# A change to a kernel

A Trainium2 kernel in raw Bass. Each change is traced through the code before it is run; then its result is given, and at the end why.

## The inputs

From the reference program:

~~~python
D_MODEL = 2048
BATCH = 1
SEQ = 256
DEPTH = 1
N_Q_HEADS = 16
N_KV_HEADS = 4
Q_GROUP = N_Q_HEADS // N_KV_HEADS
HEAD_DIM = 128
WINDOW = 128
BLOCK = 128
ATTN_WIDTH = N_Q_HEADS * HEAD_DIM
KV_WIDTH = N_KV_HEADS * HEAD_DIM
SSM_WIDTH = D_MODEL // 2
SSM_GROUP = 16
SSM_GROUPS = SSM_WIDTH // SSM_GROUP
SSM_STATE = 64
DT_MIN = 1e-3
DT_MAX = 1e-1
PEER_HEADS = 8
N_KEYS = 128
N_EXPERTS = N_KEYS * N_KEYS
PEER_QDIM = 256
PEER_HALF = PEER_QDIM // 2
PEER_TOPK = 16
PEER_TOKEN_BLOCK = 128
RMS_EPS = 1e-6
IN_WIDTH = ATTN_WIDTH + 2 * KV_WIDTH + SSM_WIDTH + 2 * D_MODEL
IN_SPLITS = (ATTN_WIDTH, ATTN_WIDTH + KV_WIDTH, ATTN_WIDTH + 2 * KV_WIDTH,
             ATTN_WIDTH + 2 * KV_WIDTH + SSM_WIDTH,
             ATTN_WIDTH + 2 * KV_WIDTH + SSM_WIDTH + D_MODEL)
DEPTH_2 = 2
N_MIXERS = 2
N_LAYERS_A = (DEPTH_2 + 1) // 2
N_LAYERS_B = DEPTH_2 // 2
DSA_PATTERNS = ((128, 1), (512, 4), (2048, 16))
DSA_GROUPS = len(DSA_PATTERNS)
DSA_HEADS = 16
DSA_HEAD_DIM = 128
def setup_inputs(seed=0):
    out = dict(first_inputs(seed))
    for name, value in second_inputs(seed + 1).items():
        if name != "x":
            out[name + "_2"] = value
    return out
def setup_inputs(seed=0):
    import zlib
    import numpy as np
    out = dict(_drawn_inputs(seed))
    spreads = {}
    factors = {'mix_norm_g': 4.53,
     'q_norm_g': 8.0,
     'k_norm_g': 8.0,
     'attn_sink': 5.259,
     'ssm_a_re': 8.0,
     'ssm_b_re': 3.217,
     'ssm_b_im': 3.179,
     'ssm_c_re': 3.21,
     'ssm_c_im': 3.207,
     'ffn_norm_g': 3.057,
     'mla_q_norm_2': 8.0,
     'mla_kv_norm_2': 8.0,
     'ln_g_2': 3.99,
     'ln_b_2': 3.876}
    for name, (base, spread) in spreads.items():
        noise = np.random.default_rng([zlib.crc32(name.encode()), seed]).standard_normal(out[name].shape)
        drawn = base * np.exp(spread * noise) if base else spread * noise
        out[name] = __import__('jax').numpy.asarray(drawn.astype(out[name].dtype))
    for name, factor in factors.items():
        out[name] = (out[name] * factor).astype(out[name].dtype)
    return out
~~~

## The kernel

This version passes the check below. Parts that the changes do not touch are left out, as marked.

~~~python
from contextlib import ExitStack
import numpy as np
import concourse.bass as bass
from concourse import mybir
F32 = mybir.dt.float32
F32R = mybir.dt.float32r
I32 = mybir.dt.int32
U32 = mybir.dt.uint32
ALU = mybir.AluOpType
ACT = mybir.ActivationFunctionType
AX_X = mybir.AxisListType.X
ds = bass.ds
P = 128
SEQ = 256
NT = SEQ // P
D = 2048
KT = D // P
NC = 512
PK = 2
PARTS = KT // PK
RING = 4
HEADS = 16
HD = 128
QUAD = NC // HD
# ... lines 25 to 28 left out
SSM_C = 16
# ... lines 30 to 33 left out
CHUNKS = SEQ // CHUNK
POWERS = CHUNK + 1
PADDED = POWERS + 1
SSM_COLS = CHUNK * 2 * SSM_C
# ... lines 38 to 40 left out
NKEYS = 128
# ... lines 42 to 44 left out
QR = 512
# ... lines 46 to 66 left out
ROWS = 4
NVEC = 42
# ... lines 69 to 73 left out
        at, n = CONST[name]
# ... lines 75 to 90 left out
def after(n, lead=0):
    return n + 1 + lead
W_U, W_G, W_K, W_V, W_Q, W_GLU, W_O, W_OUT, W_PQ = 0, 2, 10, 11, 12, 16, 20, 24, 28
W_DSA = 32
# ... lines 95 to 102 stand in the diff
X_IN, X_U, X_B = 0, (8, 10), tuple(12 + B_TURNS * k for k in range(SSM_KT))
X_K = 16 + B_TURNS * (SSM_KT - 1)
X_Q, X_MER, X_H2, X_PQ = X_K + 2, X_K + 10, X_K + 18, X_K + 26
X_DSA_IN = X_PQ + 3 * 4
# ... lines 107 to 110 left out
FULL = (NC,) * PARTS
L_YS, L_AO, L_DO, L_MO = 0, 4, 12, 20
R_IN, R_MER, R_H2, R_DSA, R_MLA, R_CQ = 0, 8, 16, 24, 32, 40
H_A, H_D, H_M = 0, HEADS, 2 * HEADS
S_A, S_D, S_M = 0, HEADS, HEADS + NG * HEADS
A_GLU, A_O, A_OUT = PARTS * (W_GLU - W_V), PARTS * (W_O - W_V), PARTS * (W_OUT - W_V)
A_END = A_OUT + PARTS * 4
# ... lines 118 to 141 left out
def a_place(u):
    return (u + PARTS // 2) % PARTS
# ... lines 144 to 162 left out
PAIR_SLABS = 5
# ... lines 164 to 173 left out
    cols = []
# ... lines 175 to 178 left out
        for kind, which in PAIR_ORDER:
# ... lines 180 to 193 left out
UQ_W = 2 * (HD + ROPE_B)
# ... lines 195 to 222 left out
        at = M_PART["z", i, PARTS - 1] + 2
# ... lines 224 to 246 left out
    at = 0
# ... lines 248 to 264 left out
        self.tensor, self.at, self.end = tensor, start, end
    def take(self, *shape):
        n = int(np.prod(shape))
        v = self.tensor[:, self.at:self.at + n]
        self.at += n
        assert self.at <= self.end, (self.at, self.end)
        if len(shape) > 1:
            names = " ".join("abcde"[:len(shape)])
            v = v.rearrange(f"p ({names}) -> p {names}", **dict(zip("abcde", shape)))
        return v
def program(nc, I, out, table, stream, wide, narrow, latent, early, matrices):
    ctx = ExitStack()
    with ctx:
        WIDTH = 53208 - 2 * RING * PK * NC - 2 * KT * SEQ
        ROUNDED = WIDTH - 2 * (2 * QR // P) * SEQ - 2 * HEADS * SEQ
        with nc.sbuf_tensor("arena_below", [P, ROUNDED], F32):
            with nc.sbuf_tensor("arena_rounded", [P, WIDTH - ROUNDED], F32R) as same:
                pass
        arena = ctx.enter_context(nc.sbuf_tensor("arena", [P, WIDTH], F32))
        w_hi = ctx.enter_context(nc.sbuf_tensor("weights_high", [P, RING, PK, NC], F32R))
        w_lo = ctx.enter_context(nc.sbuf_tensor("weights_low", [P, RING, PK, NC], F32R))
        XH = ctx.enter_context(nc.sbuf_tensor("input_high", [P, KT, SEQ], F32R))
        XL = ctx.enter_context(nc.sbuf_tensor("input_low", [P, KT, SEQ], F32R))
        PS = ctx.enter_context(nc.psum_tensor("products", [P, 8, NC], F32))
        TURN_BANK, SCORE_BANK, P_BANK, O_BANK = 4, 4, 6, 7
        KEY_BANKS = (6, 0, 0, 0)
        def sem(name):
            return ctx.enter_context(nc.semaphore(name))
        cols = Columns(arena, 0, WIDTH)
        const = cols.take(N_CONST)
        ring = cols.take(RING, PK, NC)
        X = cols.take(NT, D)
        early_in = cols.take(NVEC + PAIRS)
        vec = early_in[:, 0:NVEC]
        small = Columns(arena, cols.at, cols.at + 170)
        eps_rms, eps_ln, half_pi = small.take(1), small.take(1), small.take(1)
        full_sq, full_root, full_inv = small.take(NT), small.take(NT), small.take(NT)
# ... lines 302 to 304 left out
        ln_stats = sinks.rearrange("p a h -> p (a h)").rearrange("p (t n s) -> p t n s", t=NT, n=4)
        ln_moments = head_sq[:, 0:2 * NT].rearrange("p (t a) -> p t a", a=2)
# ... lines 307 to 317 left out
        cols = Columns(arena, phase, WIDTH)
# ... lines 319 to 332 left out
        QT = cols.take(2, QUAD, SEQ)
        PA = cols.take(2, NT, SEQ)
# ... lines 335 to 337 left out
        cols = Columns(arena, shared, WIDTH)
        BP = cols.take(UNITS, 2, CHUNK, 2, SSM_C)
        BT = cols.take(2, UNITS, P)
# ... lines 341 to 354 left out
        in_x = Columns(X.rearrange("p t d -> p (t d)"), 0, NT * D)
        bc = in_x.take(2, 2, 2, UNITS, SSM_C)
        taps_of = [bc[:, k].rearrange("p m r u c -> p (m r u c)").rearrange("p (q n) -> p q n", q=4) for k in range(2)]
        turn_t = in_x.take(4, UNITS, CHUNKS)
# ... lines 359 to 367 stand in the diff
        KK = cols.take(QUAD, NKEYS)
        key_scores = cols.take(NT, QUAD, NKEYS)
        key_left = cols.take(NT, QUAD, NKEYS)
        pairs = key_left.rearrange("p t h k -> p (t h k)").rearrange("p (m k) -> p m k", m=NT * 2)
        pairs_left = key_scores.rearrange("p t h k -> p (t h k)").rearrange("p (m k) -> p m k", m=NT * 2)
        top_v = cols.take(NT * QUAD, TOPK)
        top_i = cols.take(NT * QUAD, TOPK).bitcast(U32)
        top_f = cols.take(NT * QUAD, TOPK)
# ... lines 376 to 385 left out
        gates = cols.take(PEER_H // 2 * NT * 2, TOPK)
        acts = cols.take(2, TOPK)
# ... lines 388 to 393 stand in the diff
        causal = masks[:, NG * NT * SEQ:(NG + 1) * NT * SEQ].rearrange("p (t k) -> p t k", t=NT)
        norm = masks[:, (NG + 1) * NT * SEQ:]
# ... lines 396 to 404 left out
        QKD = cols.take(2, NG, 2, SEQ)
        VD = cols.take(2, NG, NT, HD)
        ZD = cols.take(2, SEQ)
        PD = cols.take(NT, NG * SEQ)
# ... lines 409 to 413 left out
        cols = Columns(arena, second, WIDTH)
        kpe_rows = cols.take(NT, 2, ROPE_B)
        KPE = cols.take(2, SEQ)
        QM, QPM, KM = cols.take(2, 2, SEQ), cols.take(2, SEQ), cols.take(2, 2, SEQ)
        qpe_rows = cols.take(2, NT, 2, ROPE_B)
        VM = cols.take(2, NT, 2, HD)
        PM = cols.take(2, NT, SEQ)
# ... lines 421 to 423 left out
        cols = Columns(arena, ROUNDED, WIDTH)
        CH, CL = cols.take(2 * QR // P, SEQ), cols.take(2 * QR // P, SEQ)
        ZM = cols.take(HEADS, SEQ)
        cols = Columns(same, 0, WIDTH - ROUNDED)
        CHR, CLR = cols.take(2 * QR // P, SEQ), cols.take(2 * QR // P, SEQ)
# ... lines 429 to 434 left out
        part_in = [sem(f"part_in{s}") for s in range(RING)]
        hi_made = sem("hi_made")
        lo_made = sem("lo_made")
        parts_used = sem("parts_used")
        turned_hi = sem("turned_hi")
        lhs_hi, lhs_lo = sem("lhs_hi"), sem("lhs_lo")
        evac = [sem("evac_even"), sem("evac_odd")]
        turn_ready = sem("turn_ready")
        turned = sem("turned")
# ... lines 444 to 446 left out
        roots = sem("roots")
        row_scales = sem("row_scales")
# ... lines 449 to 463 left out
        out_done = sem("out_done")
        gain_in, keys_in = sem("gain_in"), sem("keys_in")
# ... lines 466 to 471 stand in the diff
        weights_ready, diag_ready, sums_read = sem("weights_ready"), sem("diag_ready"), sem("sums_read")
        dots_ready, dots_gelu, x2_ready = sem("dots_ready"), sem("dots_gelu"), sem("x2_ready")
# ... lines 474 to 481 left out
        def fill(sp, w, lead, sources, parts=range(PARTS)):
            for u in parts:
                if PARTS * w + u >= RING:
                    sp.wait_ge(lo_made, PARTS * w + u - RING + 1 + PARTS * lead)
                sp.dma_start(ring[:, u % RING, :, 0:sources[u].shape[-1]], sources[u]).then_inc(part_in[u % RING], 16)
        def parts_of(weights, col, width=NC):
            v = weights.rearrange("(s k p) n -> s p k n", k=PK, p=P)
            return [v[s, :, :, ds(col, width)] for s in range(v.shape[0])]
        def bank(b):
            return 2 * (b % 2)
        def split_hi(act, w, lead, parts, widths=FULL):
            for u in parts:
                act.wait_ge(part_in[u % RING], 16 * (PARTS // RING * w + u // RING + 1) + 16 * (PARTS // RING) * lead)
                if PARTS * w + u >= RING:
                    act.wait_ge(parts_used, PARTS * w + u - RING + 1 + PARTS * lead)
                at = slice(0, widths[u])
                nc.scalar.activation(w_hi[:, u % RING, :, at], ring[:, u % RING, :, at], ACT.Copy).then_inc(hi_made, 1)
# ... lines 499 to 501 left out
        def split_lo(eng, ops, w, lead, parts, widths=FULL):
            for u in parts:
                eng.wait_ge(hi_made, PARTS * w + u + 1 + PARTS * lead)
                at = slice(0, widths[u])
                ops.tensor_tensor(w_lo[:, u % RING, :, at], ring[:, u % RING, :, at],
                                  w_hi[:, u % RING, :, at].bitcast(F32), op=ALU.subtract).then_inc(lo_made, 1)
        def lhs_split_hi(act, src, pairs, to=0):
            for u in pairs:
                nc.scalar.activation(XH[:, 2 * (to + u):2 * (to + u) + 2], src[:, 2 * u:2 * u + 2], ACT.Copy)\
                    .then_inc(lhs_hi, 1)
        def lhs_split_lo(dve, first, src, n_pairs, to=0):
            for u in range(n_pairs) if isinstance(n_pairs, int) else n_pairs:
                dve.wait_ge(lhs_hi, first + u + 1)
                at = slice(2 * (to + u), 2 * (to + u) + 2)
# ... lines 516 to 522 stand in the diff
                    continue
                if j == 0 and b >= 2:
                    pe.wait_ge(evac[b % 2], 2 * (b // 2) + b_lead)
                if need is not None:
                    pe.wait_ge(lhs_lo, need + j + 1)
                if turned_at is not None:
                    pe.wait_ge(turned, after(turned_at + j))
# ... lines 530 to 536 stand in the diff
                            mm = nc.tensor.matmul(PS[:, bank(b) + t, 0:width], x[:, x0 + n, at], y, start=n == 0 and m == 0,
                                                  stop=n == len(parts) * PK - 1 and m == 2)
                if NT - 1 in tiles:
                    mm.then_inc(parts_used, 1)
            return mm
        def made(eng, w, lead=0, part=PARTS - 1):
            eng.wait_ge(parts_used, PARTS * w + part + 1 + PARTS * lead)
        def moved(eng, b, lead=0):
            eng.wait_ge(evac[b % 2], 2 * (b // 2) + 2 + lead)
        def turn(pe, x, lead, blocks, need=None):
            if x >= 2:
                pe.wait_ge(turned, (x - 1 if need is None else need) + lead)
                if blocks[0].shape[1] != P:
                    pe.sem_inc(apart["pe"], 1)
            at = 0
            for b in blocks:
                k, n = b.shape
                nt = nc.tensor.transpose(PS[0:n, TURN_BANK + x % 2, at:at + k], b, ident[0:k, 0:k])
                at += k
            nt.then_inc(turn_ready, 1)
        def take_turn(act, x, lead, dst, gain=None):
            act.wait_ge(turn_ready, after(x, lead))
            b = TURN_BANK + x % 2
            for k in range(2):
# ... lines 561 to 571 stand in the diff
            if u % 2 == 0:
                pe.wait_ge(x_quarter_in[u // 2], 16)
            if u >= 4:
                pe.wait_ge(turned, after(X_IN + u - 4))
            for k in range(2):
                for t in range(NT):
                    at = (NT * k + t) * P
                    nt = nc.tensor.transpose(PS[:, start_bank(u), at:at + P], X[:, t, (2 * u + k) * P:(2 * u + k + 1) * P], ident)
            nt.then_inc(turn_ready, 1)
        def start_turn_hi(act, u):
            act.wait_ge(turn_ready, after(X_IN + u))
            for k in range(2):
                mv = nc.scalar.activation(XH[:, 2 * u + k], PS[:, start_bank(u), k * SEQ:(k + 1) * SEQ], ACT.Copy,
                                          scale=vec[:, 2 * u + k:2 * u + k + 1])
            mv.then_inc(turned_hi, 1)
        def start_turn_lo(dve, u):
            dve.wait_ge(turned_hi, R_IN + u + 1)
            for k in range(2):
                mv = nc.vector.scalar_tensor_tensor(out=XL[:, 2 * u + k], in0=PS[:, start_bank(u), k * SEQ:(k + 1) * SEQ],
# ... lines 591 to 608 left out
        def leave(act, dst, b, func):
            for t in range(NT):
                mv = nc.scalar.activation(dst[:, t], PS[:, bank(b) + t], func, scale=full_inv[:, t:t + 1])
            mv.then_inc(evac[b % 2], 2)
        def head_roots_of(act, b, w, w_lead, scr):
            made(act, w, w_lead)
            for t in range(NT):
                for h in range(QUAD):
                    nc.scalar.activation(scr[:, t, h * HD:(h + 1) * HD], PS[:, bank(b) + t, h * HD:(h + 1) * HD],
                                         ACT.Square, scale=full_inv[:, t:t + 1],
                                         accum_out=head_sq[:, t * QUAD + h:t * QUAD + h + 1])
            act.drain()
            nc.scalar.activation(head_root, head_sq, ACT.Sqrt, scale=1.0 / HD, bias=eps_rms).then_inc(head_roots, 1)
        def scale_heads(dve, b, n_use, lead, dst):
# ... lines 623 to 628 left out
            nc.vector.tensor_tensor(
# ... lines 630 to 632 left out
                op=ALU.mult).then_inc(evac[b % 2], 2)
        def o_bank(kind, h):
            return PS[:, O_BANK, (h % 2) * SEQ:(h % 2 + 1) * SEQ]
        A_TURN_BANK, A_SCORE_BANK = 4, 5
        def a_part(pe, a):
            slab, u = W_V + a // PARTS, a % PARTS
            if a < A_GLU:
                product(pe, slab - W_V + B_V, 0, slab, 0, range(PARTS), part_range=[u])
            elif a < A_O:
                b = B_GLU + 2 * (slab - W_GLU)
                if u < PARTS // 2:
                    product(pe, b, 0, slab, 0, range(0, PARTS // 2), L_YS, part_range=[u])
                else:
                    product(pe, b + 1, 0, slab, 0, range(PARTS // 2, PARTS), part_range=[u - PARTS // 2])
            else:
# ... lines 648 to 657 stand in the diff
                    pe.wait_ge(p_ready, after(H_A + h))
                    pe.wait_ge(pt_ready, 1 + h)
                    if h == 0:
# ... lines 661 to 665 left out
                if k == A_LAST:
                    i, col = h // QUAD, (h % 2) * SEQ
# ... lines 668 to 672 left out
                    for kk in range(NT):
                        mm = nc.tensor.matmul(PS[:, O_BANK, col:col + SEQ], v_rows[:, kk, i * HD:(i + 1) * HD],
                                              PTA[:, h % 2, kk * SEQ:(kk + 1) * SEQ], start=kk == 0, stop=kk == NT - 1)
                    mm.then_inc(pv_made, 1)
            for h, k in a_heads(a):
                if k == 0:
# ... lines 679 to 683 left out
                    for t in range(NT):
                        mm = nc.tensor.matmul(PS[:, A_SCORE_BANK, t * SEQ:(t + 1) * SEQ], QT[:, i % 2, c, t * P:(t + 1) * P],
                                              KTA[:, i], start=True, stop=True)
                    mm.then_inc(score_made, 1)
            j = a_turn(a)
            if j is not None:
# ... lines 690 to 692 left out
                pe.wait_ge(turned, after(X_K + j - 1))
# ... lines 694 to 697 left out
                nt.then_inc(turn_ready, 1)
            u = a_late_turn(a, A_OUT)
            if u is not None:
                pe.wait_ge(merged, 1 + u // 2 + 1)
                pe.wait_ge(score_read, 1 + HEADS)
# ... lines 703 to 712 stand in the diff
                    act.wait_ge(p_turned, 1 + after(h))
                    act.wait_ge(pv_made, 1 + max(h - 1, 0))
                    nc.scalar.activation(PTA[:, h % 2], PS[:, P_BANK], ACT.Copy).then_inc(pt_ready, 1)
                if k == A_LAST:
                    act.wait_ge(pv_made, 1 + after(h))
                    nc.scalar.activation(YT[:, h], o_bank("A", h), ACT.Copy).then_inc(o_read, 1)
            j = a_turn(a)
            if j is not None:
# ... lines 721 to 723 left out
                act.wait_ge(turn_ready, after(X_K + j))
                if i >= 2:
                    act.wait_ge(score_made, QUAD * (i - 1))
                nc.scalar.activation(dst[:, 2 * u:2 * u + 2], PS[:, A_TURN_BANK].rearrange("p (k t) -> p k t", k=2), ACT.Copy,
                                     scale=gain).then_inc(turned, 1)
            for h, k in a_heads(a):
                if k == 1:
                    act.wait_ge(bias_ready, after(H_A + h))
                    for t in range(NT):
                        nc.scalar.activation(sink_exp[:, h % 2, t:t + 1], sinks[:, 1, h:h + 1], ACT.Exp,
                                             bias=exp_bias[:, h % 2, t:t + 1])
                    for t in range(NT):
                        e = nc.scalar.activation(PA[:, h % 2, t], PA[:, h % 2, t], ACT.Exp, scale=SCALE_A,
                                                 bias=exp_bias[:, h % 2, t:t + 1], accum_out=exp_sum[:, h % 2, t:t + 1])
# ... lines 738 to 762 left out
            if 0 <= i < 4 and m == PARTS // 2:
                made(act, W_GLU + i, 0, PARTS // 2 - 1)
                wait_from(act, gated, i)
                nc.scalar.activation(gate_rows[:, 0], PS[:, bank(0):bank(0) + 2], ACT.Sigmoid).then_inc(evac[0], 2)
            u = a_late_turn(a, A_OUT)
            if u is not None:
                x, to = X_MER + u, 2 * a_place(u)
                made(act, W_O + 3, 0, u)
                act.wait_ge(turn_ready, after(x))
                for k in range(2):
                    mv = nc.scalar.activation(XH[:, to + k], PS[:, TURN_BANK + x % 2, k * SEQ:(k + 1) * SEQ], ACT.Copy)
# ... lines 774 to 790 stand in the diff
            i, m = divmod(a - 2 * PARTS, PARTS)
            for h, k in a_heads(a):
                if k == 1:
# ... lines 794 to 796 left out
                    nc.vector.reciprocal(exp_inv[:, h % 2], exp_sum[:, h % 2])
# ... lines 798 to 801 left out
            if 0 <= i < QUADS and m == 0:
                if i == 0:
                    ys_here(dve)
                if i >= 2:
                    dve.wait_ge(turn_ready, after(X_Q + 2 * (i - 2) + 1))
                scale_heads(dve, B_Q + i, 1, i, rows[:, i % 2])
            for h, k in a_heads(a):
                if k == 0:
                    dve.wait_ge(score_made, after(S_A + h))
                    dve.wait_ge(p_turned, 1 + max(h - 1, 0))
                    for t in range(NT):
                        mv = nc.vector.scalar_tensor_tensor(out=PA[:, h % 2, t], in0=dist[:, t], scalar=sinks[:, 0, h:h + 1],
# ... lines 814 to 842 left out
            if 1 <= i <= 4 and m == 0:
# ... lines 844 to 846 left out
                nc.vector.tensor_tensor(gate_rows[:, 0], PS[:, bank(b):bank(b) + 2], GA[:, :, at], op=ALU.mult)\
                    .then_inc(evac[b % 2], 2)
# ... lines 849 to 851 left out
            if u is not None:
                x, to = X_MER + u, 2 * a_place(u)
                dve.wait_ge(turned_hi, R_MER + u + 1)
                for k in range(2):
                    mv = nc.vector.tensor_tensor(XL[:, to + k], PS[:, TURN_BANK + x % 2, k * SEQ:(k + 1) * SEQ],
                                                 XH[:, to + k].bitcast(F32), op=ALU.subtract)
                mv.then_inc(turned, 1)
            i, m = divmod(a - A_OUT, PARTS)
            if 1 <= i <= 4 and m == 0:
                b, at = B_OUT + i - 1, slice((i - 1) * NC, i * NC)
                if i == 1:
# ... lines 863 to 877 stand in the diff
            p, m = divmod(n, PAIR_PARTS)
            if p < DSA_PAIRS and 20 <= m:
# ... lines 880 to 883 left out
        D_TURN_BANK, D_SCORE_BANK = 4, 5
        D_BLOCKS = ((0, 0), (0, 1), (1, 1))
        def head_pe(pe, hh, k):
            p, head, buf = hh // 2, H_D + hh, hh % 2
            slab = B_DSA + PAIR_SLABS * p
            xs = X_DSA + PAIR_TURNS * p + (4 if buf else 0)
            if k < NG:
                s = S_D + NG * hh + k
                pe.wait_ge(turned, after(X_DSA + PAIR_TURNS * p + ((0, 1, 2), (4, 5, 6))[buf][k]))
                pe.wait_ge(score_read, 1 + s)
                at = 0
                for t in range(NT):
                    seen = (t + 1) * P
                    mm = nc.tensor.matmul(PS[:, D_SCORE_BANK, at:at + seen], QKD[:, buf, k, 0, t * P:(t + 1) * P],
# ... lines 898 to 923 left out
        def head_dve(dve, hh, k):
            p, head, buf = hh // 2, H_D + hh, hh % 2
            par2 = head % 2
            if 1 <= k <= NG:
# ... lines 928 to 933 left out
                for t in range(NT):
                    seen = (t + 1) * P
                    mv = nc.vector.tensor_tensor(PD[:, t, g * seen:(g + 1) * seen], PS[:, D_SCORE_BANK, at:at + seen],
# ... lines 937 to 958 left out
                nc.vector.tensor_tensor(YD[:, hh], o_bank("D", hh), ZD[:, buf], op=ALU.mult).then_inc(o_read, 1)
# ... lines 960 to 1083 left out
        M_TURN_BANK, M_SCORE_BANK = 4, 5
# ... lines 1085 to 1090 left out
        def mla_emptied(eng, kind, i, so_far=2):
# ... lines 1092 to 1400 left out
        def rope(dve, src, dst, cos, sin, half, signal=None, amount=0, w=None):
# ... lines 1402 to 1456 left out
        def slab_moments(dve, n, tiles=range(NT)):
            dve.drain()
            for t in tiles:
                nc.vector.bn_stats(out=ln_stats[:, t, n], in_=X[:, t, n * NC:(n + 1) * NC])
# ... lines 1461 to 1468 left out
        def sqrt_table(act):
            nc.scalar.activation(spare, eps_ln, ACT.Sqrt)
# ... lines 1471 to 1621 left out
        SUM_BANKS = (2, 3, 6, 7)
# ... lines 1623 to 1660 left out
        def add_row(dve, h, n):
# ... lines 1662 to 1664 left out
            nc.vector.scalar_tensor_tensor(out=X[:, 1], in0=row_place("up", h, n), scalar=weights[:, h % 2, n:n + 1],
                                           in1=X[:, 1], op0=ALU.mult, op1=ALU.add).then_inc(up_added, 1)
            dve.drain()
        def add_sums(dve, j):
            dve.wait_ge(up_used, up_count(2 * j + 1, TOPK - 1) + 1)
            for q in range(4):
                at = slice(q * NC, (q + 1) * NC)
                a = nc.vector.tensor_tensor(X[:, j % 2, at], PS[:, SUM_BANKS[q]], X[:, j % 2, at], op=ALU.add)
                if j == ROW_HEADS // 2 - 1:
                    a.then_inc(x2_ready, 1)
            if j < ROW_HEADS // 2 - 1:
                a.then_inc(sums_read, 1)
        def sum_row(pe, h, n):
# ... lines 1678 to 1684 stand in the diff
            row_here(pe, "up", h, n)
            row = row_place("up", h, n)
            pe.wait_ge(diag_ready, d + 1)
            last = h % 2 and (n == TOPK - 1 or by_dve(h, n + 1) and n == TOPK - 2)
            for q in range(4):
                mm = nc.tensor.matmul(PS[:, SUM_BANKS[q]], diag[:, d % ROWS], row[:, q * NC:(q + 1) * NC],
                                      start=h % 2 == 0 and n == 0, stop=bool(last))
            mm.then_inc(up_used, 1)
# ... lines 1693 to 1695 left out
        def spread_weight(act, h, n):
# ... lines 1697 to 1699 left out
            if d >= ROWS:
                act.wait_ge(up_used, d - ROWS + 1)
            nc.scalar.activation(diag[:, d % ROWS], ident, ACT.Copy, scale=weights[:, h % 2, n:n + 1]).then_inc(diag_ready, 1)
# ... lines 1703 to 1780 left out
        def rows_dve(dve, h, n):
# ... lines 1782 to 1784 left out
            if r is not None:
                if r == 2 and i == 0:
                    dve.wait_ge(lo_made, PARTS * (W_PQ + r))
                if i < RING:
                    split_lo(dve, nc.vector, W_PQ + r, 0, [i])
                if i in (6, 8, 10, 12):
                    split_lo(dve, nc.vector, W_PQ + r, 0, [RING + (i - 6) // 2])
                if r == 3 and i in (20, 22, 24, 26):
                    split_lo(dve, nc.vector, W_DSA, 0, [(i - 20) // 2])
# ... lines 1794 to 1798 left out
            if h == ROW_HEADS - 1 and n == 2:
                dve.wait_ge(pos_in, 16)
# ... lines 1801 to 1808 stand in the diff
        def turn_queries(pe, r, u):
            if u == 0:
                moved(pe, B_PQ[r])
            turn(pe, X_PQ + 3 * r + 1 + u, 0, [q_rows[:, t, k * P:(k + 1) * P] for k in (2 * u, 2 * u + 1) for t in range(NT)])
        def score_keys(pe, r):
            pe.wait_ge(turned, after(X_PQ + 3 * r + 2))
            if r == 1:
                pe.wait_ge(key_scores_in, 2)
            for t in range(NT):
                for h in range(QUAD):
                    mm = nc.tensor.matmul(PS[:, KEY_BANKS[r] + t, h * NKEYS:(h + 1) * NKEYS],
                                          QK[:, h, t * P:(t + 1) * P], KK[:, h], start=True, stop=True)
                mm.then_inc(key_scores_made, 1)
        def load_keys(act, r):
            for s, name in enumerate(("peer_sub_keys_1", "peer_sub_keys_2")):
                act.dma_start(key_rows.rearrange("p (h s) d -> p s h d", s=2)[:, s],
                              I[name][0].rearrange("h k d -> k h d")[:, 2 * r:2 * r + 2]).then_inc(keys_in, 16)
        def take_keys(act, r):
            x = X_PQ + 3 * r
            if r:
                act.wait_ge(key_scores_made, 2 * r)
            act.wait_ge(turn_ready, after(x))
            nc.scalar.activation(KK.rearrange("p h k -> p (h k)"), PS[:, TURN_BANK + x % 2], ACT.Copy).then_inc(turned, 1)
        def take_query_rows(act, r):
            made(act, W_PQ + r)
            b = B_PQ[r]
# ... lines 1835 to 1841 stand in the diff
                act.wait_ge(key_scores_made, 2 * r + t + 1)
                nc.scalar.activation(key_scores[:, t].rearrange("p h k -> p (h k)"), PS[:, KEY_BANKS[r] + t], ACT.Copy)\
                    .then_inc(key_scores_in, 1)
        def take_gates(act, chosen):
            _, m0, m1 = CHOSEN[chosen]
            act.wait_ge(gate_args, chosen + 1)
            nc.scalar.activation(gate_e[:, m0:m1], gate_e[:, m0:m1], ACT.Exp).then_inc(gate_exps, 1)
        TURNS_HI, TURNS_LO, TURNS, DECAY = range(PARS)
        SSM_TURN_BANK, BU_BANK, TAP_BANK, Y_BANK = 4, 5, 6, 7
# ... lines 1851 to 1858 left out
        def wait_from(eng, s, n):
            if n > 0:
                eng.wait_ge(s, n)
# ... lines 1862 to 2313 left out
        def _(sp):
# ... lines 2315 to 2358 left out
            for q in range(4):
                at = slice(q * NC, (q + 1) * NC)
                sp.wait_ge(ln_done, PARTS + q + 1)
                sp.dma_start(out[0].rearrange("(t p) d -> p t d", p=P)[:, :, at], X[:, :, at]).then_inc(out_done, 16)
            sp.wait_ge(out_done, 64)
        @block.gpsimd
        def _(pool):
            for started in from_one:
                pool.sem_inc(started, 1)
            def rounds(w, n):
                with pool.Fori(0, n) as i:
                    split_lo(pool, nc.gpsimd, w, i, range(PARTS))
# ... lines 2371 to 2374 left out
            for n in range(-PARTS, SSM_SLOTS):
                if n == -1:
                    pool.wait_ge(par_ready, 3)
                    nc.gpsimd.memset(padded, 0.0).then_inc(zeroed, 1)
# ... lines 2379 to 2386 stand in the diff
                load_row(pool, kind, h, n)
            pool.wait_ge(lo_made, PARTS * (W_DSA + 1))
            rounds(W_DSA + 1, QUADS * DSA_ROUNDS + 3)
# ... lines 2390 to 2392 left out
        def _(act):
# ... lines 2394 to 2411 left out
            for n in range(-PARTS, SSM_SLOTS):
                w, u = ssm_part(n + RING)
                split_hi(act, w, 0, [u])
                ssm_act(act, n)
            finish_y(act, SSM_KT - 1)
            for a in range(A_OUT + PARTS // 2):
                hi_part(act, PARTS * W_V + a + RING)
                a_act(act, a)
            act.dma_start(gain_all, I["ffn_norm_g"].to_broadcast([P, D])).then_inc(gain_in, 16)
# ... lines 2421 to 2444 stand in the diff
                    if not by_dve(h, n):
                        spread_weight(act, h, n)
# ... lines 2447 to 2487 left out
        def _(dve):
# ... lines 2489 to 2499 left out
            for u in range(RING):
                split_lo(dve, nc.vector, W_U + 1, 0, [u])
                if u == 1:
                    dve.wait_ge(roots, 1)
                    nc.vector.reciprocal(full_inv, full_root).then_inc(row_scales, 1)
# ... lines 2505 to 2510 left out
            for n in range(-PARTS, SSM_SLOTS):
                ssm_dve(dve, n)
                split_lo(dve, nc.vector, *ssm_part_of(n + RING))
# ... lines 2514 to 2534 stand in the diff
                if h and h % 2 == 0:
                    add_sums(dve, h // 2 - 1)
                weigh_head(dve, h)
                for n in range(TOPK):
                    if h + 1 < ROW_HEADS:
                        dot_row(dve, h + 1, n)
                    elif by_dve(h, n):
# ... lines 2542 to 2570 left out
        def _(pe):
# ... lines 2572 to 2574 left out
            for u in range(PARTS):
                product(pe, B_U, 0, W_U, 0, range(PARTS), part_range=[u], turned_at=X_IN)
                if u < 2:
                    for k in range(2):
                        start_turn_pe(pe, RING + 2 * u + k)
            for n in range(-PARTS, SSM_SLOTS):
# ... lines 2581 to 2597 stand in the diff
            for h in range(ROW_HEADS):
                for n in range(TOPK):
                    if not by_dve(h, n):
# ... lines 2601 to 2610 left out
            for n in range(RING, DSA_PARTS):
                slab, u = divmod(n, PARTS)
                if slab == 0:
                    pe.wait_ge(turned, after(X_DSA_IN + 4 + u // 2))
# ... lines 2615 to 2667 left out
~~~

## The check

Each version is built for the chip and then run in the instruction-level simulator with its race detector on. The run must end, and the outputs must be finite and agree with the reference within bounds. A version can fail by a data race, a semaphore race, a deadlock, NaN or inf, wrong values, a read of memory that it has not written, or a refusal by the build. The simulator fills memory that was never written with NaN and refuses most reads of bytes that still belong to an earlier tile.

## Change 1, to the kernel above

~~~diff
--- before.py
+++ after.py
@@ -95,8 +95,8 @@
 DSA_ROUNDS = 3 * NG + 1
 W_DO = W_DSA + QUADS * DSA_ROUNDS
 W_CQ = W_DO + 4
-B_U, B_G, B_K, B_V, B_Q, B_GLU, B_O, B_OUT, B_DSA = 0, 2, 10, 11, 12, 16, 24, 28, 38
-B_PQ = (32, 33, 34, 36)
+B_U, B_G, B_K, B_V, B_Q, B_GLU, B_O, B_OUT, B_DSA = 0, 2, 10, 11, 12, 16, 24, 28, 40
+B_PQ = (32, 34, 36, 38)
 B_DO = B_DSA + QUADS * DSA_ROUNDS
 B_CQ = B_DO + 4
 B_TURNS = 4
@@ -359,9 +359,8 @@
         cos_t, sin_t = in_x.take(2, 4 * CHUNKS), in_x.take(2, 4 * CHUNKS)
         cols = Columns(arena, phase, WIDTH)
         h2 = cols.take(NT, D)
-        up_rows, down_rows = cols.take(ROWS, D), cols.take(ROWS, D)
+        down_rows = cols.take(ROWS, D)
         gain_all = down_rows[:, ROWS - 1]
-        row_scratch = up_rows[:, 0]
         q_rows = cols.take(NT, NC)
         key_rows = q_rows.rearrange("p t (h k) -> p (t h) k", k=NKEYS)[:, 0:QUAD]
         QK = cols.take(QUAD, SEQ)
@@ -388,6 +387,9 @@
         acts_g = cols.take(2, TOPK)
         weights = cols.take(2, TOPK)
         diag = cols.take(ROWS, P)
+        assert cols.at <= WIDTH - ROWS * D
+        up_rows = arena[:, WIDTH - ROWS * D:WIDTH].rearrange("p (n d) -> p n d", n=ROWS)
+        held = same[:, WIDTH - ROUNDED - ROWS * D:WIDTH - ROUNDED].rearrange("p (a s k n) -> p a s k n", a=2, s=RING, k=PK)
         cols = Columns(arena, phase, WIDTH)
         masks = cols.take(N_TABLE - N_CONST)
         mask = masks[:, 0:NG * NT * SEQ].rearrange("p (g t k) -> p g t k", g=NG, t=NT)
@@ -466,6 +468,7 @@
         key_scores_made, key_scores_in, tops_read = sem("key_scores_made"), sem("key_scores_in"), sem("tops_read")
         gate_args, gate_exps = sem("gate_args"), sem("gate_exps")
         h2_ready = sem("h2_ready")
+        row_squares, queries_made = sem("row_squares"), sem("queries_made")
         experts_ready = sem("experts_ready")
         up_in, down_in = [sem(f"up_in{g}") for g in range(ROWS)], [sem(f"down_in{g}") for g in range(ROWS)]
         up_used, up_added, down_used = sem("up_used"), sem("up_added"), sem("down_used")
@@ -516,7 +519,7 @@
                 nc.vector.tensor_tensor(XL[:, at], src[:, 2 * u:2 * u + 2], XH[:, at].bitcast(F32),
                                         op=ALU.subtract).then_inc(lhs_lo, 1)
         def product(pe, b, b_lead, w, w_lead, parts, need=None, width=NC, part_range=None, x0=0, turned_at=None,
-                    tiles=range(NT)):
+                    tiles=range(NT), beyond_ring=False):
             parts = list(parts)
             for j, u in enumerate(parts):
                 if part_range and j not in part_range:
@@ -530,7 +533,10 @@
                 pe.wait_ge(lo_made, PARTS * w + u + 1 + PARTS * w_lead)
                 for k in range(PK):
                     n = j * PK + k
-                    hi, lo = w_hi[:, u % RING, k, 0:width], w_lo[:, u % RING, k, 0:width]
+                    if beyond_ring and u >= RING:
+                        hi, lo = (held[:, a, u - RING, k, 0:width] for a in range(2))
+                    else:
+                        hi, lo = w_hi[:, u % RING, k, 0:width], w_lo[:, u % RING, k, 0:width]
                     for t in tiles:
                         at = slice(t * P, (t + 1) * P)
                         for m, (x, y) in enumerate(((XH, hi), (XL, hi), (XH, lo))):
@@ -561,11 +567,6 @@
                 kw = {} if gain is None else {"scale": gain(k)}
                 mv = nc.scalar.activation(dst[:, k], PS[:, b, k * SEQ:(k + 1) * SEQ], ACT.Copy, **kw)
             mv.then_inc(turned, 1)
-        def row_roots(act, src, scr, n):
-            for t in range(NT):
-                nc.scalar.activation(scr, src[:, t], ACT.Square, accum_out=full_sq[:, t:t + 1])
-                act.drain()
-            nc.scalar.activation(full_root, full_sq, ACT.Sqrt, scale=1.0 / n, bias=eps_rms).then_inc(roots, 1)
         def start_bank(u):
             return TURN_BANK + u % 4
         def start_turn_pe(pe, u):
@@ -648,10 +649,8 @@
                 x0 = 2 * (a_place(u) - u)
                 if a < A_OUT:
                     product(pe, B_O + slab - W_O, 0, slab, 0, range(PARTS), L_AO, part_range=[u], x0=x0)
-                elif a < A_END:
+                else:
                     product(pe, B_OUT + slab - W_OUT, 0, slab, 0, range(PARTS), part_range=[u], x0=x0, turned_at=X_MER)
-                else:
-                    query_part(pe, slab - W_PQ, u)
         def a_pe(pe, a):
             for h, k in a_heads(a):
                 if k == A_TURN:
@@ -703,10 +702,7 @@
                 turn(pe, X_MER + u, 0, [GB[:, t, k * P:(k + 1) * P] for k in (2 * u, 2 * u + 1) for t in range(NT)])
             u = a_late_turn(a, A_END)
             if u is not None:
-                moved(pe, B_OUT + u // 2)
-                turn(pe, X_H2 + u, 0, [X[:, t, k * P:(k + 1) * P] for k in (2 * u, 2 * u + 1) for t in range(NT)])
-            if a == A_END + 3:
-                turn_keys(pe, 0)
+                x_turn_pe(pe, u)
         def a_act(act, a):
             for h, k in a_heads(a):
                 if k == A_TURN:
@@ -774,17 +770,7 @@
                 mv.then_inc(turned_hi, 1)
             u = a_late_turn(a, A_END)
             if u is not None:
-                x, to = X_H2 + u, 2 * a_place(u)
-                made(act, W_OUT + 3, 0, u)
-                act.wait_ge(turn_ready, after(x))
-                for k in range(2):
-                    mv = nc.scalar.activation(XH[:, to + k], PS[:, TURN_BANK + x % 2, k * SEQ:(k + 1) * SEQ], ACT.Copy,
-                                              scale=vec[:, 16 + 2 * u + k:17 + 2 * u + k])
-                mv.then_inc(turned_hi, 1)
-            if a == A_END + 3:
-                row_roots(act, X, row_scratch, D)
-                act.wait_ge(turned, after(X_H2 + 7))
-                take_keys(act, 0)
+                x_turn_hi(act, u)
         def a_dve(dve, a):
             if a == 0:
                 scale_heads(dve, B_K, 0, 0, ks_rows)
@@ -863,15 +849,139 @@
                     dve.wait_ge(x_in, 16)
                 made(dve, W_OUT + i - 1)
                 nc.vector.tensor_tensor(X[:, :, at], PS[:, bank(b):bank(b) + 2], X[:, :, at], op=ALU.add).then_inc(evac[b % 2], 2)
+                slab_moments(dve, i - 1)
             u = a_late_turn(a, A_END)
             if u is not None:
-                x, to = X_H2 + u, 2 * a_place(u)
-                dve.wait_ge(turned_hi, R_H2 + u + 1)
-                for k in range(2):
-                    mv = nc.vector.scalar_tensor_tensor(out=XL[:, to + k], in0=PS[:, TURN_BANK + x % 2, k * SEQ:(k + 1) * SEQ],
-                                                        scalar=vec[:, 16 + 2 * u + k:17 + 2 * u + k],
-                                                        in1=XH[:, to + k].bitcast(F32), op0=ALU.mult, op1=ALU.subtract)
-                mv.then_inc(turned, 1)
+                x_turn_lo(dve, u)
+        def x_turn_pe(pe, u):
+            moved(pe, B_OUT + u // 2)
+            turn(pe, X_H2 + u, 0, [X[:, t, k * P:(k + 1) * P] for k in (2 * u, 2 * u + 1) for t in range(NT)])
+        def x_turn_hi(act, u):
+            x, to = X_H2 + u, 2 * a_place(u)
+            made(act, W_OUT + 3, 0, u)
+            act.wait_ge(turn_ready, after(x))
+            for k in range(2):
+                mv = nc.scalar.activation(XH[:, to + k], PS[:, TURN_BANK + x % 2, k * SEQ:(k + 1) * SEQ], ACT.Copy,
+                                          scale=vec[:, 16 + 2 * u + k:17 + 2 * u + k])
+            mv.then_inc(turned_hi, 1)
+        def x_turn_lo(dve, u):
+            x, to = X_H2 + u, 2 * a_place(u)
+            dve.wait_ge(turned_hi, R_H2 + u + 1)
+            for k in range(2):
+                mv = nc.vector.scalar_tensor_tensor(out=XL[:, to + k], in0=PS[:, TURN_BANK + x % 2, k * SEQ:(k + 1) * SEQ],
+                                                    scalar=vec[:, 16 + 2 * u + k:17 + 2 * u + k],
+                                                    in1=XH[:, to + k].bitcast(F32), op0=ALU.mult, op1=ALU.subtract)
+            mv.then_inc(turned, 1)
+        def hold_hi(act, u):
+            act.wait_ge(part_in[u % RING], 16 * (PARTS // RING * W_PQ + u // RING + 1))
+            nc.scalar.activation(held[:, 0, u - RING], ring[:, u % RING], ACT.Copy).then_inc(hi_made, 1)
+        def hold_lo(eng, ops, u):
+            eng.wait_ge(hi_made, PARTS * W_PQ + u + 1)
+            ops.tensor_tensor(held[:, 1, u - RING], ring[:, u % RING], held[:, 0, u - RING].bitcast(F32), op=ALU.subtract)\
+                .then_inc(lo_made, 1)
+        def first_queries_pe(pe):
+            for u in range(PARTS):
+                mm = query_part(pe, 0, u, [0])
+                if u in (1, 2):
+                    x_turn_pe(pe, u + 5)
+                if u == 3:
+                    turn_keys(pe, 0)
+            mm.then_inc(queries_made, 1)
+            for u in range(PARTS):
+                query_part(pe, 0, u, [1])
+                if u == 0:
+                    turn_tile_queries(pe, 0)
+                if u == 1:
+                    score_tile_keys(pe, 0)
+            turn_tile_queries(pe, 1)
+            query_part(pe, 1, 0)
+            score_tile_keys(pe, 1)
+            turn_keys(pe, 1)
+            for u in range(1, PARTS):
+                query_part(pe, 1, u)
+        def turn_tile_queries(pe, t):
+            pe.wait_ge(evac[0], B_PQ[0] + t + 1)
+            turn(pe, X_PQ + 1 + t, 0, [q_rows[:, t, k * P:(k + 1) * P] for k in range(QUAD)])
+        def score_tile_keys(pe, t):
+            pe.wait_ge(turned, after(X_PQ + 1 + t))
+            for h in range(QUAD):
+                mm = nc.tensor.matmul(PS[:, KEY_BANKS[0] + t, h * NKEYS:(h + 1) * NKEYS],
+                                      QK[:, h, t * P:(t + 1) * P], KK[:, h], start=True, stop=True)
+            mm.then_inc(key_scores_made, 1)
+        def next_hi(act, u):
+            act.wait_ge(part_in[u], 16 * (PARTS // RING * (W_PQ + 1) + 1))
+            made(act, W_PQ, 0, u)
+            nc.scalar.activation(w_hi[:, u], ring[:, u], ACT.Copy).then_inc(hi_made, 1)
+        def take_tile_rows(act, t):
+            if t == 0:
+                act.wait_ge(row_scales, 2)
+                act.wait_ge(queries_made, 1)
+            else:
+                made(act, W_PQ)
+            nc.scalar.activation(q_rows[:, t], PS[:, bank(B_PQ[0]) + t], ACT.Copy, scale=full_inv[:, t:t + 1]).then_inc(evac[0], 1)
+        def take_tile_queries(act, t):
+            x = X_PQ + 1 + t
+            act.wait_ge(turn_ready, after(x))
+            nc.scalar.activation(QK[:, :, t * P:(t + 1) * P], PS[:, TURN_BANK + x % 2].rearrange("p (k t) -> p k t", k=QUAD),
+                                 ACT.Copy).then_inc(turned, 1)
+        def take_tile_scores(act, t):
+            act.wait_ge(key_scores_made, t + 1)
+            nc.scalar.activation(key_scores[:, t].rearrange("p h k -> p (h k)"), PS[:, KEY_BANKS[0] + t], ACT.Copy)\
+                .then_inc(key_scores_in, 1)
+        def first_queries_act(act):
+            hold_hi(act, 5)
+            x_turn_hi(act, 6)
+            act.wait_ge(row_squares, 1)
+            nc.scalar.activation(full_root, full_sq, ACT.Sqrt, bias=eps_rms).then_inc(roots, 1)
+            x_turn_hi(act, 7)
+            hold_hi(act, 6)
+            act.wait_ge(turned, after(X_H2 + 7))
+            take_keys(act, 0)
+            hold_hi(act, 7)
+            take_tile_rows(act, 0)
+            take_tile_queries(act, 0)
+            next_hi(act, 0)
+            take_tile_scores(act, 0)
+            load_keys(act, 1)
+            for u in range(1, RING):
+                next_hi(act, u)
+            take_tile_rows(act, 1)
+            take_tile_queries(act, 1)
+            take_tile_scores(act, 1)
+            take_gates(act, 0)
+            take_keys(act, 1)
+            split_hi(act, W_PQ + 1, 0, range(RING, RING + 2))
+            take_gates(act, 1)
+            split_hi(act, W_PQ + 1, 0, range(RING + 2, PARTS))
+            take_query_rows(act, 1)
+            act.sem_inc(evac[1], 8)
+            for u in range(2):
+                take_turn(act, X_PQ + 4 + u, 0, QK[:, 2 * u:2 * u + 2])
+            load_keys(act, 2)
+            split_hi(act, W_PQ + 2, 0, range(RING))
+        def first_queries_dve(dve):
+            a_dve(dve, A_END)
+            dve.drain()
+            for t in range(NT):
+                nc.vector.bn_aggr(out=ln_moments[:, t], in_=ln_stats[:, t].rearrange("p n s -> p (n s)"))
+            dve.drain()
+            nc.vector.tensor_tensor(full_sq, ln_moments[:, :, 0], ln_moments[:, :, 0], op=ALU.mult)
+            dve.drain()
+            nc.vector.tensor_tensor(full_sq, full_sq, ln_moments[:, :, 1], op=ALU.add).then_inc(row_squares, 1)
+            x_turn_lo(dve, 6)
+            dve.wait_ge(lo_made, PARTS * W_PQ + RING + 1)
+            hold_lo(dve, nc.vector, 5)
+            x_turn_lo(dve, 7)
+            hold_lo(dve, nc.vector, 6)
+            dve.wait_ge(roots, 2)
+            nc.vector.reciprocal(full_inv, full_root).then_inc(row_scales, 1)
+            hold_lo(dve, nc.vector, 7)
+            dve.drain()
+            dve.wait_ge(gain_in, 16)
+            for t in range(NT):
+                m = nc.vector.scalar_tensor_tensor(out=h2[:, t], in0=X[:, t], scalar=full_inv[:, t:t + 1], in1=gain_all,
+                                                   op0=ALU.mult, op1=ALU.mult)
+            m.then_inc(h2_ready, 1)
         def hi_part(act, n):
             split_hi(act, n // PARTS, 0, [n % PARTS])
         def head_steps(n):
@@ -1678,7 +1788,6 @@
             d = up_count(h, n)
             if h % 2 == 0 and n == 0:
                 if h == 0:
-                    moved(pe, B_PQ[1])
                     pe.wait_ge(key_scores_in, 2)
                 else:
                     pe.wait_ge(sums_read, h // 2)
@@ -1801,8 +1910,9 @@
                 rope_angles(dve)
             if h == ROW_HEADS - 1 and n == 8:
                 rope_tables(dve)
-        def query_part(pe, r, u):
-            product(pe, B_PQ[r], 0, W_PQ + r, 0, range(PARTS), part_range=[u], x0=2 * (a_place(u) - u), turned_at=None if r else X_H2)
+        def query_part(pe, r, u, tiles=range(NT)):
+            return product(pe, B_PQ[r], 0, W_PQ + r, 0, range(PARTS), part_range=[u], x0=2 * (a_place(u) - u),
+                           turned_at=None if r else X_H2, tiles=tiles, beyond_ring=r == 0)
         def turn_keys(pe, r):
             pe.wait_ge(keys_in, 32 * (r + 1))
             turn(pe, X_PQ + 3 * r, 0, [key_rows[:, h] for h in range(QUAD)])
@@ -1835,7 +1945,7 @@
             act.wait_ge(h2_ready, 1)
             for t in range(NT):
                 q = nc.scalar.activation(q_rows[:, t], PS[:, bank(b) + t], ACT.Copy, scale=full_inv[:, t:t + 1])
-            q.then_inc(evac[b % 2], 6 if r == 1 else 2)
+            q.then_inc(evac[b % 2], 2)
         def take_key_scores(act, r):
             act.wait_ge(tops_read, r)
             for t in range(NT):
@@ -2379,8 +2489,13 @@
                 ssm_pool(pool, n)
             pool.wait_ge(lo_made, PARTS * W_V + RING)
             split_lo(pool, nc.gpsimd, W_V, 0, range(RING, PARTS))
-            rounds(W_Q, 4 * 4 + 2)
+            rounds(W_Q, 4 * 4)
+            split_lo(pool, nc.gpsimd, W_PQ, 0, range(RING))
+            hold_lo(pool, nc.gpsimd, RING)
+            pool.wait_ge(lo_made, PARTS * (W_PQ + 1))
+            split_lo(pool, nc.gpsimd, W_PQ + 1, 0, range(RING))
             pool.wait_ge(h2_ready, 1)
+            pool.wait_ge(parts_used, PARTS * (W_PQ + 1))
             for kind, h, n in ROW_ORDER:
                 if kind == "down" and n == 0 and (h < 3 or h % 4 == 0):
                     pool.wait_ge(experts_ready, h // 4 + 3 if h >= 4 else h + 1)
@@ -2421,24 +2536,13 @@
             load_keys(act, 0)
             act.dma_start(pos_keep, I["positions_2"].rearrange("a (t p) -> p (a t)", p=P),
                           allow_slow_non_contiguous=True).then_inc(pos_in, 16)
-            for a in range(A_OUT + PARTS // 2, A_END + PARTS):
+            for a in range(A_OUT + PARTS // 2, A_END):
                 hi_part(act, PARTS * W_V + a + RING)
                 a_act(act, a)
-            for r in range(2):
-                if r:
-                    take_keys(act, r)
-                    split_hi(act, W_PQ + r + 1, 0, range(2, RING))
-                take_query_rows(act, r)
-                for u in range(2):
-                    take_turn(act, X_PQ + 3 * r + 1 + u, 0, QK[:, 2 * u:2 * u + 2])
-                load_keys(act, r + 1)
-                if r == 0:
-                    split_hi(act, W_PQ + 1, 0, range(RING, RING + 2))
-                    take_key_scores(act, 0)
-                    split_hi(act, W_PQ + 1, 0, range(RING + 2, PARTS))
-                    split_hi(act, W_PQ + 2, 0, range(2))
-            for chosen in range(2):
-                take_gates(act, chosen)
+                if a == A_END - PARTS:
+                    sqrt_table(act)
+            hold_hi(act, RING)
+            first_queries_act(act)
             for h in range(ROW_HEADS):
                 gelu_head(act, h)
                 for n in range(TOPK):
@@ -2514,21 +2618,16 @@
                 if n < 0:
                     ssm_parameters(dve, 2 * PARTS + n)
             take_y(dve, SSM_KT - 1)
-            for a in range(A_END + PARTS):
+            for a in range(A_END):
                 a_dve(dve, a)
-            dve.wait_ge(roots, 2)
-            nc.vector.reciprocal(full_inv, full_root)
-            dve.drain()
-            dve.wait_ge(gain_in, 16)
-            for t in range(NT):
-                m = nc.vector.scalar_tensor_tensor(out=h2[:, t], in0=X[:, t], scalar=full_inv[:, t:t + 1], in1=gain_all,
-                                                   op0=ALU.mult, op1=ALU.mult)
-            m.then_inc(h2_ready, 1)
+            first_queries_dve(dve)
             for chosen in range(2):
                 for step in range(CHOICES - 1):
                     choose(dve, chosen, step)
             for n in range(TOPK):
                 dot_row(dve, 0, n)
+                if n % 2 and n // 2 < RING:
+                    split_lo(dve, nc.vector, W_PQ + 1, 0, [RING + n // 2])
             for chosen in range(2):
                 choose(dve, chosen, CHOICES - 1)
             for h in range(ROW_HEADS):
@@ -2581,17 +2680,10 @@
                 w, u = ssm_part(n)
                 product(pe, w - W_U + B_U, 0, w, 0, range(PARTS), part_range=[u])
                 ssm_pe(pe, n)
-            for a in range(A_END + PARTS):
+            for a in range(A_END):
                 a_part(pe, a)
                 a_pe(pe, a)
-            query_part(pe, 1, 0)
-            for u in range(2):
-                turn_queries(pe, 0, u)
-            query_part(pe, 1, 1)
-            score_keys(pe, 0)
-            turn_keys(pe, 1)
-            for u in range(2, PARTS):
-                query_part(pe, 1, u)
+            first_queries_pe(pe)
             for u in range(2):
                 turn_queries(pe, 1, u)
             score_keys(pe, 1)
~~~

### Trace

1. Hunks in order.
 - Constants: `B_PQ` becomes (32, 34, 36, 38), `B_DSA` 40.
 - Layout: `up_rows` moves to the last 8192 columns; `held` is an F32R view of the same columns; `row_scratch` goes.
 - New semaphores `row_squares`, `queries_made`.
 - `product`: `beyond_ring` reads `held` for u >= 4.
 - `row_roots` goes; `a_part`, `a_pe`, `a_act` stop at A_END.
 - `a_dve`: `slab_moments` after each residual slab, into `ln_stats`.
 - New helpers for the late turns, `hold_hi`/`hold_lo`, and the per-tile first query slab (banks 0, 1, 4 to 7; `evac`, `turned`, `key_scores_made`).
 - `sum_row` loses `moved(pe, B_PQ[1])`; `take_query_rows` increments by 2.
 - Pool: 16 rounds, then explicit splits and one hold, then `parts_used` before the rows.
 - Act, DVE and PE main loops call the new helpers; DVE splits parts 4 to 7 of W_PQ+1 between dots.

2. Evacuation counts. Even products 0 to 30 leave evac[0] at 32, odd 1 to 31 leave evac[1] at 32. Product 32 waits for 2*16 = 32. `take_tile_rows` adds 1 twice: 33, 34, and `turn_tile_queries` waits for 32+t+1. Product 34 waits for 34, `take_query_rows(1)` gives 36, `moved(pe, 34)` waits for 36. r = 2 and 3 give 38 and 40; product 40 waits for 40. Odd numbers 33 to 39 are unused: `act.sem_inc(evac[1], 8)` gives 40, and product 41 waits for 40. The PE's wait for 32 in `moved(pe, B_OUT + 3)` precedes that increment through `turn_ready`. Counts agree.

3. Removed `moved` in `sum_row`. SUM_BANKS are 2, 3, 6, 7. Query products now all have `bank(b)` = 0, so banks 2 and 3 last held product 31, whose evacuation the PE waited for in `x_turn_pe(6)`. Banks 6 and 7 hold key scores, covered by `key_scores_in` 2. Closed.

4. Held weights. `same` has 4096 + 8192 = 12288 columns; `held` takes columns 4096 to 12288, and 2*4*2*512 = 8192 fits the rearrange. Each `held[:, a, u-4]` is [P, 2, 512], matching the ring part, and the F32R output is written by ACT, Pool or DVE before the PE reads it. Part 4 is written by ACT then Pool, 5 to 7 by ACT then DVE; the PE waits `lo_made` 8*28+u+1. Does an `up` row overwrite them early? Pool waits `parts_used` >= 8*29, and `parts_used` moves only in the tile-1 pass. Closed. `up_rows` against the other row-phase columns is guarded by the new assert; its value depends on left-out sizes. Later uses of the tail are left out too.

5. Old data under moved buffers. `gain_all` now begins at phase + 10240 and `key_rows` at phase + 12288; both DMAs are issued after `a_act(A_OUT + 3)`. The exact attention layout and `a_late_turn` are left out. The output product reads XH, not GB or YT, so those buffers should be dead once the last X_MER turn is taken.

6. Norm. `bn_stats` per 512 columns follows `slab_moments`' own drain; `bn_aggr` follows another, giving mean and variance. mean^2 + variance is the mean square, so Sqrt with `bias=eps_rms` and no 1/D is right. `roots` and `row_scales` reach 2; the reciprocal waits for `roots` 2. `ln_stats` overlays `sinks`: are later reads of `sinks` lost? The printed reads are rows 0 and 1 in attention heads, finished before A_OUT; other uses would be in left-out lines.

7. Late turns. PE turns 6 and 7 follow query parts 1 and 2. Turn 6 waits for `moved(B_OUT+3)`, which `a_dve(dve, A_END)` supplies. DVE calls `a_dve(A_END)` while PE and ACT make no matching call; a late turn at A_END itself would hang, but `a_late_turn` is left out. The explicit 6 and 7 cover what remains if A_END yields none.

8. Cycle test. ACT: hold 5, turn 6, root, turn 7, hold 6, keys, hold 7, tile rows 0. DVE: squares, lo 6, hold 5, lo 7, hold 6, reciprocal, hold 7. The root needs only `row_squares`, issued before lo 6. PE part 5 needs hold 5, part 6 hold 6 and turn 6, part 7 hold 7 and turn 7; none needs the query rows. `queries_made` is then raised by the tile-0 matmul of part 7, which carries no other increment. ACT's `take_tile_queries(0)` needs the turn after tile-1 part 0. `next_hi(u)` needs tile-1 part u. `take_tile_scores(1)` needs `query_part(1, 0)`, whose lo Pool makes after `lo_made` 8*29. No cycle.

9. Key and query rows. `key_rows` is exactly tile 0 of `q_rows`. `take_tile_rows(0)` follows `take_keys(0)`, which waited for the key transpose. `load_keys(1)` follows `take_tile_queries(0)`, which waited for the query transpose. `take_keys(1)` waits `key_scores_made` 2 before replacing KK. Transposes X_PQ, +1, +2, +3 alternate banks 4, 5 and each waits for the turn two earlier. Closed.

10. Ring and `lo_made` order. Pool makes W_PQ parts 0 to 4; DVE part 5 first waits `PARTS * W_PQ + RING + 1`. Pool waits for 8*29 before W_PQ+1 parts 0 to 3. Then DVE makes part 4: `split_lo` waits only `hi_made`, and ACT's hi of part 4 needs `parts_used` 8*29+1, which implies only Pool's part 0. Could DVE's increment stand in for Pool's part 3? DVE reaches it after `dot_row(dve, 0, 1)`, which uses rows Pool loads after those splits in its own program. The Trainium skill states GpSimd's queue is strict FIFO per Q7, but also that consecutive Pool instructions are not a barrier between cores. So a long chain separates them, with no direct wait on `lo_made`, whereas `rows_dve` has one before W_PQ+2. This is the thinnest ordering in the change.

11. Remaining liveness. DVE's lo 4 to 7 need ACT's hi 4 to 7, which sit between `take_gates(0)` and `take_query_rows(1)`. The gates need DVE's earlier `choose` steps, placed before the dots; dots need only Pool's rows. ACT's `split_hi` of W_PQ+2 parts 0 to 3 needs fills released by DVE's lo 4 to 7, at n = 1, 3, 5, 7, all before `gelu_head`. Closed.

12. Weighing. The counts, banks and waits balance and no certain fault appears. The riskiest new access is the use of `held` beneath `up_rows`, closed by `pool.wait_ge(parts_used, PARTS * (W_PQ + 1))`. The leading possible fault is a semaphore race on `lo_made` at W_PQ+1 part 4, followed by overlaps or a late turn in left-out lines. The forecast is a pass, with moderate confidence.

Verdict before the run: it passes the check (chance of passing: 64 in 100).

### Result

The version failed with a semaphore race.

~~~text
SemaphoreRace: DVE (I-10004) increments semaphore 105:lo_made from 236 to 237 and is not ordered after SP (I-26603)'s wait for it >= 234, which can be met by Pool (I-1836) (incremented it to 234) and also by this update: on hardware the wait may pass after either.
~~~

## Trying a fix

Step 10 found it. SP's wait for 234 releases W_PQ+1 part 5; Pool's part 1 makes 234, while DVE's part 4 makes 237, ordered only after part 0's 233. DVE must first wait for Pool's four: 8*29 + 4 = 236. Other printed handoffs already wait.

~~~diff
--- before.py
+++ after.py
@@ -2627,4 +2627,6 @@
             for n in range(TOPK):
                 dot_row(dve, 0, n)
+                if n == 1:
+                    dve.wait_ge(lo_made, PARTS * (W_PQ + 1) + RING)
                 if n % 2 and n // 2 < RING:
                     split_lo(dve, nc.vector, W_PQ + 1, 0, [RING + n // 2])
~~~

The wait orders 237 after Pool's increments to 233 through 236, which meet SP's waits for parts 4 to 7. It adds no cycle: Pool makes those parts before any expert row, and they need only `next_hi` and earlier fills. No count or buffer changes. The remaining risk is a second fault in the row phase that this race hid, such as an overlap at the moved `up_rows`. Chance of passing: 82 in 100.

The patched version passed the check.

The run confirms that with `dve.wait_ge(lo_made, PARTS * (W_PQ + 1) + RING)` the race is gone and nothing else fails the check; the patched version was not run on a chip. The patch cures the fault and keeps the whole change. It gives up DVE's freedom to split part 4 while Pool's splits are unfinished. The forecast's "they need only `next_hi` and earlier fills" is false: Pool also waits for 232, which needs DVE's holds.

## Why change 1 failed

A counter cannot tell whose increment arrived. For a wait for at least a count, an increment that it did not count is safe when ordered after the wait or after the increments that it counted; here DVE's was neither. The message shows that the check applies this rule. Before the change, `rounds(W_Q, 4 * 4 + 2)` kept slabs 12 to 29 on Pool alone, and `rows_dve` waited before DVE began slab 30.

On a chip, an early pass needs DVE's increment to precede one of Pool's. DVE first uses rows Pool loads later, which makes that unlikely; but the Trainium skill says consecutive Pool instructions do not order the cores, so harm is neither shown nor excluded (not run).

The trace in hindsight. Step 10 reached the place and asked "Could DVE's increment stand in for Pool's part 3?", then let "a long chain separates them" stand in for a wait, though it called this "the thinnest ordering in the change". It assumed that Pool's later row loads prove its splits complete, directly before citing the warning that they do not. It also never listed SP's waits in `fill`, `sp.wait_ge(lo_made, PARTS * w + u - RING + 1 + PARTS * lead)`, one by one.

Other handoffs showed the pattern: `pool.wait_ge(lo_made, PARTS * W_V + RING)`, `dve.wait_ge(lo_made, PARTS * W_PQ + RING + 1)` and `pool.wait_ge(lo_made, PARTS * (W_PQ + 1))` each precede a change of incrementing engine.

Step 12 ranked this first among the possible faults yet forecast a pass. Its further doubts, the overlaps of steps 4 to 6 and the turn at A_END in step 7, concern lines the patched version keeps, and it passes the check.

To carry over. When a change hands a shared counting semaphore from one engine to another, list every waiter on the earlier counts and find a wait, direct or through a chain of waits, that puts the new engine's first increment after the old engine's increments that each waiter counts, or after that waiter's wait; Pool's later row loads here gave no such wait.
